# A change to a kernel

A Trainium2 kernel in Tile. Each change is traced through the code before it is run; then its result is given, and at the end why.

## The inputs

From the reference program:

~~~python
D_MODEL = 2048
BATCH = 1
SEQ = 512
DEPTH = 1
NORM_EPS = 1e-6
N_BRANCH = 4
BRANCH_WIDTH = D_MODEL // 2
NUM_BUCKETS = 32
MAX_DISTANCE = 128
A_QK_DIM = 64
A_V_DIM = 2 * A_QK_DIM
A_HEADS = BRANCH_WIDTH // A_V_DIM
A_WIDTH = A_HEADS * A_V_DIM
Q_BLOCK = 128
B_HEAD_DIM = 64
B_HEADS = BRANCH_WIDTH // B_HEAD_DIM
B_KV_HEADS = B_HEADS // 4
B_WIDTH = B_HEADS * B_HEAD_DIM
WINDOW = 128
C_HEAD_DIM = 64
C_HEADS = BRANCH_WIDTH // C_HEAD_DIM
C_WIDTH = C_HEADS * C_HEAD_DIM
C_GROUPS = 2
C_STATE = 128
C_CONV = 4
CHUNK = 128
C_CONV_CH = C_WIDTH + 2 * C_GROUPS * C_STATE
D_WIDTH = BRANCH_WIDTH
D_CONV = 31
IN_SPLITS = (
    2 * A_HEADS * A_QK_DIM, 2 * A_HEADS * A_QK_DIM, A_WIDTH, A_WIDTH,
    B_WIDTH, B_KV_HEADS * B_HEAD_DIM, B_KV_HEADS * B_HEAD_DIM, B_WIDTH,
    C_CONV_CH, C_HEADS, C_WIDTH,
    2 * D_WIDTH, D_WIDTH,
    N_BRANCH * D_MODEL,
)
N_IN = sum(IN_SPLITS)
kernel_name = "hybrid_diffattn_swa_ssd_conformer"
_first_inputs = setup_inputs
~~~

The reference program's inputs, by name, type and shape:

~~~text
x: float32 [1, 512, 2048]
norm_w: float32 [1, 2048]
w_in: float32 [1, 2048, 20496]
diff_lambda: float32 [1, 4, 64]
diff_subln_w: float32 [1, 128]
swa_sinks: float32 [1, 16]
ssd_conv_w: float32 [1, 4, 1536]
ssd_conv_b: float32 [1, 1536]
ssd_dt_bias: float32 [1, 16]
ssd_a_log: float32 [1, 16]
ssd_d: float32 [1, 16]
ssd_norm_w: float32 [1, 1024]
conf_conv_w: float32 [1, 31, 1024]
conf_conv_b: float32 [1, 1024]
conf_ln_w: float32 [1, 1024]
conf_ln_b: float32 [1, 1024]
w_branch: float32 [1, 4, 1024, 2048]
w_out: float32 [1, 2048, 2048]
rel_bias: float32 [32, 24]
final_norm_w: float32 [2048]
~~~

## The kernel

This version passes the check below.

~~~python
import math
from contextlib import ExitStack
import numpy as np
import concourse.bass as bass
import concourse.tile as tile
from concourse import mybir
from concourse._compat import with_exitstack
from concourse.masks import make_identity, make_upper_triangular
F32 = mybir.dt.float32
F32R = mybir.dt.float32r
BF16 = mybir.dt.bfloat16
AF = mybir.ActivationFunctionType
ALU = mybir.AluOpType
AX = mybir.AxisListType
PSUM = bass.MemoryType.PSUM
DRAM = bass.MemoryType.DRAM
P = 128
S = 512
D = 2048
NT = S // P
KT = D // P
BW = 1024
NB = BW // P
EPS = 1e-6
BIG = -1e30
LAM_INIT = 0.8 - 0.6 * math.exp(-0.3 * 0)
AQ, AK, AV, AG = 0, 1024, 2048, 3072
BQ, BK, BV, BG = 4096, 5120, 5376, 5632
CX, CB, CC = 6656, 7680, 7936
CDT, CZ = 8192, 8208
DV, DGT, DG = 9232, 10256, 11280
MG = 12304
GLA = 4
DLAG = 2
PLA = 6
def build_sequence():
    seq = []
    def proj(col):
        for half in range(2):
            seq.append(("p", col, half))
    def gates(br):
        def gate(c):
            proj(MG + br * D + c * P)
        for c in range(GLA):
            gate(c)
        for c in range(KT):
            seq.append(("u", br, c))
            if c + GLA < KT:
                gate(c + GLA)
    for g in range(2):
        proj(CB + g * P)
        proj(CC + g * P)
        for j in range(4):
            proj(CX + (g * 4 + j) * P)
        for j in range(4):
            proj(CZ + (g * 4 + j) * P)
    gates(2)
    for c in range(NB + DLAG):
        if c < NB:
            proj(DV + c * P)
            proj(DGT + c * P)
        if c >= DLAG:
            proj(DG + (c - DLAG) * P)
    gates(3)
    for h in range(8):
        proj(AQ + h * P)
        proj(AK + h * P)
        proj(AV + h * P)
        proj(AG + h * P)
    gates(0)
    for j in range(2):
        proj(BK + j * P)
        proj(BV + j * P)
    for j in range(8):
        proj(BQ + j * P)
        proj(BG + j * P)
    gates(1)
    for eb in range(3):
        for k2 in range(KT // 2):
            seq.append(("o", eb * S, k2 * 2, 2, S))
    for eh in range(2):
        for k4 in range(KT // 4):
            seq.append(("o", 3 * S + eh * 256, k4 * 4, 4, 256))
    return seq
@with_exitstack
def hybrid_trunk(ctx, tc, x, norm_w, w_in, diff_lambda, diff_subln_w, swa_sinks, ssd_conv_w,
                 ssd_conv_b, ssd_dt_bias, ssd_a_log, ssd_d, ssd_norm_w, conf_conv_w, conf_conv_b,
                 conf_ln_w, conf_ln_b, w_branch, w_out, rel_bias, final_norm_w, onehot, ext, out,
                 dbg=None):
    nc = tc.nc
    V, A, G, T = nc.vector, nc.scalar, nc.gpsimd, nc.tensor
    const = ctx.enter_context(tc.tile_pool(name="const", bufs=1))
    hp = ctx.enter_context(tc.tile_pool(name="hp", bufs=4))
    mp = ctx.enter_context(tc.tile_pool(name="mp", bufs=4))
    yp = ctx.enter_context(tc.tile_pool(name="yp", bufs=NB))
    wp = ctx.enter_context(tc.tile_pool(name="wp", bufs=3))
    tp = ctx.enter_context(tc.tile_pool(name="tp", bufs=12))
    sp = ctx.enter_context(tc.tile_pool(name="sp", bufs=4))
    ps = ctx.enter_context(tc.tile_pool(name="ps", bufs=1, space=PSUM))
    dram = ctx.enter_context(tc.tile_pool(name="dram", bufs=1, space=DRAM))
    def acc_tile():
        return ps.tile([P, S], F32, tag="acc", bufs=3, name="acc")
    def tr_tile():
        return ps.tile([P, S], F32, tag="tr", bufs=2, name="tr")
    def s_tile(m):
        return ps.tile([P, S], F32, tag=f"s{m}", name=f"s{m}")
    def o_tile():
        return ps.tile([P, S], F32, tag="o", name="o")
    def tmp(n=S):
        return tp.tile([P, 544], F32, tag="t", name="t")[:, :n]
    def keep(tag):
        return yp.tile([P, S], F32, tag=tag, name="keep_" + tag)
    def split(src, hi, lo):
        A.copy(hi, src)
        V.tensor_tensor(lo, src, hi.bitcast(F32), op=ALU.subtract)
    xt = []
    for t in range(NT):
        xx = mp.tile([P, D], F32, tag="m", name="xt")
        nc.sync.dma_start(xx, x[0, t * P:(t + 1) * P, :])
        xt.append(xx)
    nw4 = keep("yh")
    nc.scalar.dma_start(nw4[:4], bass.AP(norm_w.tensor, norm_w.offset, [[S, 4], [1, S]]))
    ident = const.tile([P, P], F32, name="ident")
    make_identity(nc, ident)
    mhalf = const.tile([P, 8], F32, name="mhalf")
    G.memset(mhalf, -0.5)
    tri = const.tile([P, P], F32, name="tri")
    anti = const.tile([P, P], F32, name="anti")
    ones = const.tile([P, P], F32, name="ones")
    rows = const.tile([P, 3, P], F32, name="rows")
    def pow_rstd(dst, src, n, scale):
        u = sp.tile([P, 8], F32, tag="pw", name="pw")
        V.tensor_scalar(u[:, :n], src, scale, EPS, op0=ALU.mult, op1=ALU.add)
        G.tensor_tensor(dst, u[:, :n], mhalf[:, :n], op=ALU.pow)
    nwb = []
    for r in range(4):
        pt = tr_tile() if r % 2 == 0 else s_tile(r // 2)
        T.matmul(pt, lhsT=ident[:4, r:r + 1].to_broadcast([4, P]), rhs=nw4[:4, :], start=True, stop=True)
        w = keep("yh")
        A.copy(w, pt)
        nwb.append(w)
    hhq = [hp.tile([P, 4, S], F32R, tag="hh", name="hh") for _ in range(4)]
    hlq = [hp.tile([P, 4, S], F32R, tag="hl", name="hl") for _ in range(4)]
    hh = [hhq[k // 4][:, k % 4, :] for k in range(KT)]
    hl = [hlq[k // 4][:, k % 4, :] for k in range(KT)]
    ssq = const.tile([P, NT, 2], F32, name="ssq")
    sst = const.tile([P, NT], F32, name="sst")
    rst = const.tile([P, NT], F32, name="rst")
    banks = [acc_tile, acc_tile, acc_tile, lambda: s_tile(0), lambda: s_tile(1), tr_tile, tr_tile, o_tile]
    for t in range(NT):
        for c in range(2):
            junk = tp.tile([P, 1088], BF16, tag="t", name="junk")[:, :2 * S]
            A.activation(junk, xt[t][:, c * 2 * S:(c + 1) * 2 * S], AF.Square, accum_out=ssq[:, t, c:c + 1])
        V.tensor_tensor(sst[:, t:t + 1], ssq[:, t, 0:1], ssq[:, t, 1:2], op=ALU.add)
        pow_rstd(rst[:, t:t + 1], sst[:, t:t + 1], 1, 1.0 / D)
        dg = tmp(P)
        V.tensor_scalar(dg, ident, rst[:, t:t + 1], None, op0=ALU.mult)
        for c in range(4):
            xw = keep("yl")
            (G if c == 3 else V).tensor_tensor(xw, xt[t][:, c * S:(c + 1) * S], nwb[c], op=ALU.mult)
            pt = banks[(t * 4 + c) % 8]()
            for b in range(4):
                T.matmul(pt[:, b * P:(b + 1) * P], lhsT=xw[:, b * P:(b + 1) * P], rhs=dg, start=True, stop=True)
            ptv = pt.rearrange("p (k r) -> p k r", k=4)
            hi = hhq[c][:, :, t * P:(t + 1) * P]
            A.copy(hi, ptv)
            V.tensor_tensor(hlq[c][:, :, t * P:(t + 1) * P], ptv, hi.bitcast(F32), op=ALU.subtract)
    make_upper_triangular(nc, tri, 1.0, True)
    G.memset(anti, 0.0)
    G.affine_select(anti, anti, [[1, P]], ALU.not_equal, 1.0, base=-(P - 1), channel_multiplier=1)
    G.memset(ones, 1.0)
    def bcast_row(ap, n, name, src=None):
        t = const.tile([P, n], F32, name=name)
        G.dma_start(t, bass.AP(ap.tensor, ap.offset, [[0, P], [1, n]]))
        return t
    VR = [("cb", ssd_conv_b, 12), ("fb", conf_conv_b, 8), ("lw", conf_ln_w, 8),
          ("lb", conf_ln_b, 8), ("sn", ssd_norm_w, 8), ("sl", diff_subln_w, 1), ("cw", ssd_conv_w, 48)]
    base, off = 0, {}
    for nm, ap, n in VR:
        G.dma_start(rows[base:base + n, 0, :], bass.AP(ap.tensor, ap.offset, [[P, n], [1, P]]))
        off[nm] = base
        base += n
    NV = base
    for a in range(2):
        G.dma_start(rows[:124, 1 + a, :],
                    bass.AP(conf_conv_w.tensor, conf_conv_w.offset + a * 124 * P, [[P, 124], [1, P]]))
    cols = const.tile([P, NV + 248], F32, name="cols")
    pt = tr_tile()
    T.transpose(pt[:, :NV], rows[:NV, 0, :], ident[:NV, :NV])
    for a in range(2):
        T.transpose(pt[:, (a + 1) * P:(a + 1) * P + 124], rows[:124, 1 + a, :], ident[:124, :124])
    V.tensor_copy(cols[:, :NV], pt[:, :NV])
    for a in range(2):
        V.tensor_copy(cols[:, NV + a * 124:NV + (a + 1) * 124], pt[:, (a + 1) * P:(a + 1) * P + 124])
    def col(nm, i):
        return cols[:, off[nm] + i:off[nm] + i + 1]
    seq = build_sequence()
    w_in_v = w_in[0].rearrange("(k p) n -> p k n", p=P)
    w_br_v = w_branch[0].rearrange("b (k p) n -> b p k n", p=P)
    w_out_v = w_out[0].rearrange("(k p) n -> p k n", p=P)
    pieces = {}
    last_w = []
    state = {"made": 0, "used": 0}
    def make_piece(i):
        key = seq[i]
        late = False
        if key[0] == "p":
            _, a, b = key
            src, sh = w_in_v[:, b * 8:(b + 1) * 8, a:a + P], [P, 8, P]
        elif key[0] == "u":
            _, a, b = key
            src, sh = w_br_v[a, :, :, b * P:(b + 1) * P], [P, 8, P]
        else:
            _, e0, k0, nk, ne = key
            src, sh = w_out_v[:, k0:k0 + nk, e0:e0 + ne], [P, nk, ne]
            late = e0 == 3 * S + 256
        raw = wp.tile(sh, F32, tag="wr", name="wr")
        nc.sync.dma_start(raw, src)
        if late:
            if not last_w:
                for _ in range(4):
                    last_w.append(mp.tile([P, 2, 4, 256], F32R, tag="m", name="last_w"))
            hi, lo = last_w[key[2] // 4][:, 0], last_w[key[2] // 4][:, 1]
        else:
            hi = wp.tile(sh, F32R, tag="wh", name="wh")
            lo = wp.tile(sh, F32R, tag="wl", name="wl")
        A.copy(hi, raw)
        V.tensor_tensor(lo, raw, hi.bitcast(F32), op=ALU.subtract)
        pieces[i] = (hi, lo)
    def next_piece(key):
        i = state["used"]
        assert seq[i] == key, (seq[i], key)
        state["used"] += 1
        while state["made"] < min(len(seq), i + PLA + 1):
            make_piece(state["made"])
            state["made"] += 1
        return pieces.pop(i)
    def gemm(acc, keys, xs):
        n = 0
        last = len(keys) * 8 - 1
        for key in keys:
            wh, wl = next_piece(key)
            for k in range(8):
                xh, xl = xs[n]
                T.matmul(acc, lhsT=wh[:, k, :], rhs=xh, start=(n == 0), stop=False)
                T.matmul(acc, lhsT=wh[:, k, :], rhs=xl, start=False, stop=False)
                T.matmul(acc, lhsT=wl[:, k, :], rhs=xh, start=False, stop=(n == last))
                n += 1
    hx = list(zip(hh, hl))
    def proj(c):
        acc = acc_tile()
        gemm(acc, [("p", c, 0), ("p", c, 1)], hx)
        return acc
    def silu_of(acc, dst):
        sg = tmp()
        A.activation(sg, acc, AF.Sigmoid)
        V.tensor_tensor(dst, acc, sg, op=ALU.mult)
    merged = [None] * KT
    def gates(br, ys, first):
        sgs = {}
        def gate(c):
            acc = proj(MG + br * D + c * P)
            sg = tmp()
            A.activation(sg, acc, AF.Sigmoid)
            sgs[c] = sg
        for c in range(GLA):
            gate(c)
        for c in range(KT):
            acc = acc_tile()
            gemm(acc, [("u", br, c)], ys)
            if first:
                if c % 4 == 0:
                    merged[c // 4] = mp.tile([P, 4, S], F32, tag="m", name="merged")
                V.tensor_tensor(merged[c // 4][:, c % 4, :], acc, sgs.pop(c), op=ALU.mult)
            else:
                u = tmp()
                V.tensor_tensor(u, acc, sgs.pop(c), op=ALU.mult)
                m = merged[c // 4][:, c % 4, :]
                G.tensor_tensor(m, m, u, op=ALU.add)
            if c + GLA < KT:
                gate(c + GLA)
    def y_pair():
        return (yp.tile([P, S], F32R, tag="yh", name="yh"), yp.tile([P, S], F32R, tag="yl", name="yl"))
    def dump(nm, ys):
        if dbg is not None and nm in dbg:
            for c, (hi, lo) in enumerate(ys):
                t = tmp()
                V.tensor_tensor(t, hi.bitcast(F32), lo.bitcast(F32), op=ALU.add)
                nc.sync.dma_start(dbg[nm][c * P:(c + 1) * P, :], t)
    def row_of_tokens(cols4):
        pt = tr_tile()
        for t in range(NT):
            T.matmul(pt[:, t * P:(t + 1) * P], lhsT=cols4[:, t:t + 1].to_broadcast([P, P]), rhs=ident,
                     start=True, stop=True)
        return pt
    alog = bcast_row(ssd_a_log, 16, "alog")
    dtb = bcast_row(ssd_dt_bias, 16, "dtb")
    drow = bcast_row(ssd_d, 16, "drow")
    neg_a = const.tile([P, 16], F32, name="neg_a")
    dcol = const.tile([P, 8], F32, name="dcol")
    dt = const.tile([P, 4, 16], F32, name="dt")
    acum = const.tile([P, 64], F32, name="acum")
    cdec = const.tile([P, 4, 16], F32, name="cdec")
    sdec = const.tile([P, 4, 16], F32, name="sdec")
    acum_d = dram.tile([64, P], F32, name="acum_d")
    def load_dt():
        raw = tmp(KT * 16).rearrange("p (k c) -> p k c", k=KT)
        G.dma_start(raw, w_in_v[:, :, CDT:CDT + 16])
        w = mp.tile([P, KT, P], F32R, tag="m", name="dtw")
        A.copy(w[:, :, 0:16], raw)
        V.tensor_tensor(w[:, :, 16:32], raw, w[:, :, 0:16].bitcast(F32), op=ALU.subtract)
        A.copy(w[:, :, 32:P].rearrange("p k (c n) -> p k c n", n=16), raw.unsqueeze(2).to_broadcast([P, KT, 6, 16]))
        return w
    def do_dt(w):
        acc = acc_tile()
        for k in range(KT):
            T.matmul(acc, lhsT=w[:, k, :], rhs=hh[k], start=(k == 0), stop=False)
            T.matmul(acc, lhsT=w[:, k, :], rhs=hl[k], start=False, stop=(k == KT - 1))
        draw = tmp()
        V.tensor_copy(draw[:32], acc[:32])
        pt = tr_tile()
        for t in range(NT):
            T.transpose(pt[:, t * 32:(t + 1) * 32], draw[:32, t * P:(t + 1) * P], ident[:32, :32])
        ptv = pt[:, :P].rearrange("p (t c) -> p t c", t=NT)
        lo = tmp(64).rearrange("p (t c) -> p t c", t=NT)
        V.tensor_copy(lo, ptv[:, :, 16:32])
        v = tmp(64).rearrange("p (t c) -> p t c", t=NT)
        V.tensor_tensor(v, ptv[:, :, 0:16], lo, op=ALU.add)
        V.tensor_tensor(v, v, dtb.unsqueeze(1).to_broadcast([P, NT, 16]), op=ALU.add)
        nabs = tmp(64).rearrange("p (t c) -> p t c", t=NT)
        V.tensor_scalar(nabs, v, -1.0, None, op0=ALU.mult)
        V.tensor_tensor(nabs, nabs, v, op=ALU.min)
        u = tmp(64).rearrange("p (t c) -> p t c", t=NT)
        A.activation(u, nabs, AF.Exp)
        den = tmp(64).rearrange("p (t c) -> p t c", t=NT)
        V.tensor_scalar(den, u, 2.0, None, op0=ALU.add)
        V.reciprocal(den, den)
        s1 = u
        V.tensor_tensor(s1, u, den, op=ALU.mult)
        s2 = den
        V.tensor_tensor(s2, s1, s1, op=ALU.mult)
        pl = nabs
        V.tensor_scalar(pl, s2, 2.0 / 17, 2.0 / 15, op0=ALU.mult, op1=ALU.add)
        for n in (13, 11, 9, 7, 5, 3, 1):
            V.tensor_tensor(pl, pl, s2, op=ALU.mult)
            V.tensor_scalar(pl, pl, 2.0 / n, None, op0=ALU.add)
        V.tensor_tensor(pl, pl, s1, op=ALU.mult)
        V.tensor_scalar(v, v, 0.0, None, op0=ALU.max)
        V.tensor_tensor(dt, v, pl, op=ALU.add)
        A.activation(neg_a, alog, AF.Exp)
        V.tensor_scalar(neg_a, neg_a, -1.0, None, op0=ALU.mult)
        da = tmp(64).rearrange("p (t c) -> p t c", t=NT)
        V.tensor_tensor(da, dt, neg_a.unsqueeze(1).to_broadcast([P, NT, 16]), op=ALU.mult)
        daf = da.rearrange("p t c -> p (t c)")
        pt = tr_tile()
        T.matmul(pt[:, 0:64], lhsT=tri, rhs=daf, start=True, stop=True)
        T.matmul(pt[:, 64:128], lhsT=ones, rhs=daf, start=True, stop=True)
        V.tensor_copy(acum, pt[:, 0:64])
        A.activation(cdec.rearrange("p t c -> p (t c)"), pt[:, 64:128], AF.Exp)
        sd = sdec.rearrange("p t c -> p (t c)")
        V.tensor_tensor(sd, pt[:, 64:128], acum, op=ALU.subtract)
        A.activation(sd, sd, AF.Exp)
        pt = tr_tile()
        T.transpose(pt[:64, :P], acum, ident)
        at = tmp(P)
        V.tensor_copy(at[:64], pt[:64, :P])
        G.dma_start(acum_d, at[:64])
        dv = drow.rearrange("p (c h) -> p c h", h=2)
        for hf in range(2):
            V.tensor_copy(dcol[hf * 64:(hf + 1) * 64, :], dv[hf * 64:(hf + 1) * 64, :, hf])
    def conv4(acc, ch, dst):
        pad = tmp(S + 3)
        G.memset(pad[:, 0:3], 0.0)
        A.copy(pad[:, 3:], acc)
        c = tmp()
        V.tensor_scalar(c, pad[:, 0:S], col("cw", ch), col("cb", ch), op0=ALU.mult, op1=ALU.add)
        for j in range(1, 4):
            V.scalar_tensor_tensor(c, pad[:, j:j + S], col("cw", j * 12 + ch), c, op0=ALU.mult, op1=ALU.add)
        sg = tmp()
        A.activation(sg, c, AF.Sigmoid)
        V.tensor_tensor(dst, c, sg, op=ALU.mult)
    ys_c = []
    dtw = load_dt()
    for g in range(2):
        bT, cT = tmp(), tmp()
        conv4(proj(CB + g * P), 8 + g, bT)
        conv4(proj(CC + g * P), 10 + g, cT)
        xT = []
        for j in range(4):
            xj = keep("yh")
            conv4(proj(CX + (g * 4 + j) * P), g * 4 + j, xj)
            xT.append(xj)
        if g == 0:
            do_dt(dtw)
        dtg = dt[:, :, g * 8:(g + 1) * 8]
        xdt = mp.tile([P, NT, S], F32, tag="m", name="xdt")
        xdec = mp.tile([P, NT, S], F32, tag="m", name="xdec")
        for j in range(4):
            pt = tr_tile()
            for t in range(NT):
                T.transpose(pt[:, t * P:(t + 1) * P], xT[j][:, t * P:(t + 1) * P], ident)
            V.tensor_tensor(xdt[:, :, j * P:(j + 1) * P].rearrange("p t (h d) -> p t h d", h=2),
                            pt.rearrange("p (t h d) -> p t h d", t=NT, h=2),
                            dtg[:, :, 2 * j:2 * j + 2].unsqueeze(3).to_broadcast([P, NT, 2, 64]), op=ALU.mult)
        for t in range(NT - 1):
            G.tensor_tensor(xdec[:, t, :].rearrange("p (h d) -> p h d", h=8),
                            xdt[:, t, :].rearrange("p (h d) -> p h d", h=8),
                            sdec[:, t, g * 8:(g + 1) * 8].unsqueeze(2).to_broadcast([P, 8, 64]), op=ALU.mult)
        btok = tmp(3 * P)
        pt = tr_tile()
        for t in range(NT - 1):
            T.transpose(pt[:, t * P:(t + 1) * P], bT[:, t * P:(t + 1) * P], ident)
        A.copy(btok, pt[:, :3 * P])
        prev = [None] * NT
        for t in range(NT - 1):
            st = s_tile(t % 2)
            T.matmul(st, lhsT=btok[:, t * P:(t + 1) * P], rhs=xdec[:, t, :], start=True, stop=True)
            pv = tmp()
            if t == 0:
                V.tensor_copy(pv, st)
            else:
                V.tensor_tensor(pv.rearrange("p (h d) -> p h d", h=8),
                                prev[t].rearrange("p (h d) -> p h d", h=8),
                                cdec[:, t, g * 8:(g + 1) * 8].unsqueeze(2).to_broadcast([P, 8, 64]), op=ALU.mult)
                V.tensor_tensor(pv, pv, st, op=ALU.add)
            prev[t + 1] = pv
        sz = []
        for j in range(4):
            z = keep("yl")
            silu_of(proj(CZ + (g * 4 + j) * P), z)
            sz.append(z)
        for t in range(NT):
            se = mp.tile([P, 2, 8, P], F32, tag="m", name="se")
            row = se[:, 1]
            G.dma_start(row, bass.AP(acum_d.tensor, acum_d.offset + (t * 16 + g * 8) * P,
                                     [[0, P], [P, 8], [1, P]]))
            for h in range(8):
                i = t * 16 + g * 8 + h
                V.tensor_scalar(se[:, 0, h, :], row[:, h, :], acum[:, i:i + 1], 0.0,
                                op0=ALU.subtract, op1=ALU.min)
            A.activation(se[:, 0], se[:, 0], AF.Exp)
            pc = tr_tile()
            T.matmul(pc[:, :P], lhsT=bT[:, t * P:(t + 1) * P], rhs=cT[:, t * P:(t + 1) * P],
                     start=True, stop=True)
            cbm = tmp(P)
            V.tensor_tensor(cbm, pc[:, :P], tri, op=ALU.mult)
            V.tensor_tensor(se[:, 0], se[:, 0], cbm.unsqueeze(1).to_broadcast([P, 8, P]), op=ALU.mult)
            if t > 0:
                A.activation(row, row, AF.Exp)
                G.tensor_tensor(row, row, cT[:, t * P:(t + 1) * P].unsqueeze(1).to_broadcast([P, 8, P]),
                                op=ALU.mult)
            po = o_tile()
            for h in range(8):
                j, hf = h // 2, h % 2
                o = po[hf * 64:(hf + 1) * 64, j * P:(j + 1) * P]
                T.matmul(o, lhsT=xdt[:, t, h * 64:(h + 1) * 64], rhs=se[:, 0, h, :],
                         start=True, stop=(t == 0))
                if t > 0:
                    T.matmul(o, lhsT=prev[t][:, h * 64:(h + 1) * 64], rhs=row[:, h, :],
                             start=False, stop=True)
            for j in range(4):
                xj = xT[j][:, t * P:(t + 1) * P]
                V.scalar_tensor_tensor(xj, xj, dcol[:, g * 4 + j:g * 4 + j + 1], po[:, j * P:(j + 1) * P],
                                       op0=ALU.mult, op1=ALU.add)
        sqs = tmp()
        for j in range(4):
            V.tensor_tensor(xT[j], xT[j], sz[j], op=ALU.mult)
            if j == 0:
                A.activation(sqs, xT[j], AF.Square)
            else:
                sq = tmp()
                A.activation(sq, xT[j], AF.Square)
                G.tensor_tensor(sqs, sqs, sq, op=ALU.add)
        pt = tr_tile()
        for t in range(NT):
            T.matmul(pt[:, t:t + 1], lhsT=sqs[:, t * P:(t + 1) * P], rhs=ones[:, 0:1], start=True, stop=True)
        rs = sp.tile([P, 8], F32, tag="rs", name="rs")
        pow_rstd(rs[:, :4], pt[:, :4], 4, 1.0 / 512)
        rb = row_of_tokens(rs)
        for j in range(4):
            y = tmp()
            V.scalar_tensor_tensor(y, xT[j], col("sn", g * 4 + j), rb, op0=ALU.mult, op1=ALU.mult)
            yh, yl = y_pair()
            split(y, yh, yl)
            ys_c.append((yh, yl))
    dump("c", ys_c)
    gates(2, ys_c, True)
    cv, sgd = [], []
    csum = const.tile([P, S], F32, name="csum")
    for c in range(NB + DLAG):
        if c < NB:
            vacc = proj(DV + c * P)
            gacc = proj(DGT + c * P)
            pad = tmp(S + 30)
            G.memset(pad[:, 0:30], 0.0)
            sg = tmp()
            A.activation(sg, gacc, AF.Sigmoid)
            V.tensor_tensor(pad[:, 30:], vacc, sg, op=ALU.mult)
            y = keep("yl")
            V.tensor_scalar(y, pad[:, 0:S], cols[:, NV + c:NV + c + 1], col("fb", c), op0=ALU.mult, op1=ALU.add)
            for j in range(1, 31):
                V.scalar_tensor_tensor(y, pad[:, j:j + S], cols[:, NV + j * 8 + c:NV + j * 8 + c + 1], y,
                                       op0=ALU.mult, op1=ALU.add)
            if c == 0:
                G.tensor_copy(csum, y)
            else:
                G.tensor_tensor(csum, csum, y, op=ALU.add)
            cv.append(y)
        if c >= DLAG:
            sg = keep("yh")
            silu_of(proj(DG + (c - DLAG) * P), sg)
            sgd.append(sg)
    pm = s_tile(0)
    T.matmul(pm, lhsT=ones, rhs=csum, start=True, stop=True)
    mean = tmp()
    A.activation(mean, pm, AF.Copy, scale=1.0 / BW)
    for c in range(NB):
        (G if c % 3 == 2 else V).tensor_tensor(cv[c], cv[c], mean, op=ALU.subtract)
        if c == 0:
            A.activation(csum, cv[c], AF.Square)
        else:
            sq = tmp()
            A.activation(sq, cv[c], AF.Square)
            V.tensor_tensor(csum, csum, sq, op=ALU.add)
    pt = tr_tile()
    for t in range(NT):
        T.matmul(pt[:, t:t + 1], lhsT=csum[:, t * P:(t + 1) * P], rhs=ones[:, 0:1], start=True, stop=True)
    rs = sp.tile([P, 8], F32, tag="rs", name="rs")
    pow_rstd(rs[:, :4], pt[:, :4], 4, 1.0 / BW)
    rb = row_of_tokens(rs)
    rbs = const.tile([P, S], F32, name="rbs")
    A.copy(rbs, rb)
    ys_d = []
    for c in range(NB):
        u = tmp()
        V.tensor_tensor(u, cv[c], rbs, op=ALU.mult)
        s2 = tmp()
        A.activation(s2, u, AF.Sigmoid, bias=col("lb", c), scale=col("lw", c))
        A.activation(u, u, AF.Identity, bias=col("lb", c), scale=col("lw", c))
        G.tensor_tensor(s2, s2, sgd[c], op=ALU.mult)
        V.tensor_tensor(u, u, s2, op=ALU.mult)
        yh, yl = y_pair()
        split(u, yh, yl)
        ys_d.append((yh, yl))
    dump("d", ys_d)
    gates(3, ys_d, False)
    rel = const.tile([P, 24], F32, name="rel")
    G.dma_start(rel[:32], rel_bias)
    G.dma_start(rel[32:34], ext)
    vec_d = dram.tile([24, 640], F32, name="vec_d")
    for a in range(2):
        n = 512 if a == 0 else 128
        oh = tmp(n)
        G.dma_start(oh[:34], onehot[:, a * 512:a * 512 + n])
        pt = tr_tile()
        T.matmul(pt[:24, :n], lhsT=rel[:34], rhs=oh[:34], start=True, stop=True)
        vb = tmp(n)
        V.tensor_copy(vb[:24], pt[:24, :n])
        G.dma_start(vec_d[:, a * 512:a * 512 + n], vb[:24])
    def reversed_blocks(ap):
        (ps_, pn), (st, _) = ap.ap
        return bass.AP(ap.tensor, ap.offset + st * (P - 1), [[ps_, pn], [st * P, NT], [-st, P]])
    def scaled_queries(acc):
        q = tmp()
        A.activation(q.rearrange("p (t r) -> p t r", t=NT), reversed_blocks(acc), AF.Copy, scale=0.125)
        return q
    def toeplitz(dst, head, start, n):
        G.dma_start(dst, bass.AP(vec_d.tensor, vec_d.offset + head * 640 + start, [[1, P], [1, n]]))
    dl = const.tile([P, 256], F32, name="dl")
    G.dma_start(dl, bass.AP(diff_lambda.tensor, diff_lambda.offset, [[0, P], [1, 256]]))
    dlv = dl.rearrange("p (m a d) -> p m a d", m=2, a=2)
    lp = const.tile([P, 2, 64], F32, name="lp")
    V.tensor_tensor(lp, dlv[:, :, 0, :], dlv[:, :, 1, :], op=ALU.mult)
    l2 = const.tile([P, 2], F32, name="l2")
    V.tensor_reduce(l2, lp, axis=AX.X, op=ALU.add)
    A.activation(l2, l2, AF.Exp)
    nlam = const.tile([P, 1], F32, name="nlam")
    V.tensor_tensor(nlam, l2[:, 1:2], l2[:, 0:1], op=ALU.subtract)
    V.tensor_scalar(nlam, nlam, -LAM_INIT, None, op0=ALU.add)
    slw = const.tile([P, 1], F32, name="slw")
    V.tensor_scalar(slw, col("sl", 0), 1.0 - LAM_INIT, None, op0=ALU.mult)
    ys_a = []
    for h in range(8):
        tb = tmp()
        toeplitz(tb, h, 0, S)
        kT, vT, vtok = tmp(), tmp(), tmp()
        qT = scaled_queries(proj(AQ + h * P))
        A.copy(kT, proj(AK + h * P))
        A.copy(vT, proj(AV + h * P))
        sg = keep("yl")
        silu_of(proj(AG + h * P), sg)
        pt = tr_tile()
        for t in range(NT):
            T.transpose(pt[:, t * P:(t + 1) * P], vT[:, t * P:(t + 1) * P], ident)
        A.copy(vtok, pt)
        po = o_tile()
        ss = sp.tile([P, 8], F32, tag="ss", name="ss")
        for i in range(NT):
            n = (i + 1) * P
            mx = sp.tile([P, 2], F32, tag="mx", name="mx")
            sm = sp.tile([P, 2], F32, tag="sm", name="sm")
            pr = []
            for m in range(2):
                pm = s_tile(m)
                T.matmul(pm[:, :n], lhsT=qT[m * 64:(m + 1) * 64, i * P:(i + 1) * P],
                         rhs=kT[m * 64:(m + 1) * 64, :n], start=True, stop=True)
                p = tmp()
                V.tensor_tensor_reduce(p[:, :n], pm[:, :n], tb[:, (3 - i) * P:(3 - i) * P + n], 1.0, -3e38,
                                       ALU.add, ALU.max, mx[:, m:m + 1])
                pr.append(p)
            V.tensor_scalar(mx, mx, -1.0, None, op0=ALU.mult)
            for m in range(2):
                A.activation(pr[m][:, :n], pr[m][:, :n], AF.Exp, bias=mx[:, m:m + 1],
                             accum_out=sm[:, m:m + 1])
            V.reciprocal(sm, sm)
            V.tensor_tensor(sm[:, 1:2], sm[:, 1:2], nlam, op=ALU.mult)
            V.tensor_scalar(pr[1][:, :n], pr[1][:, :n], sm[:, 1:2], None, op0=ALU.mult)
            V.scalar_tensor_tensor(pr[0][:, :n], pr[0][:, :n], sm[:, 0:1], pr[1][:, :n],
                                   op0=ALU.mult, op1=ALU.add)
            pt = tr_tile()
            for b in range(i + 1):
                T.transpose(pt[:, b * P:(b + 1) * P], pr[0][:, b * P:(b + 1) * P], ident)
            aT = tmp()
            A.copy(aT[:, :n], pt[:, :n])
            for b in range(i + 1):
                T.matmul(po[:, i * P:(i + 1) * P], lhsT=aT[:, b * P:(b + 1) * P],
                         rhs=vtok[:, b * P:(b + 1) * P], start=(b == 0), stop=(b == i))
        on = tmp()
        for i in range(NT):
            A.activation(on[:, i * P:(i + 1) * P], po[:, i * P:(i + 1) * P], AF.Square,
                         accum_out=ss[:, i:i + 1])
        rs = sp.tile([P, 8], F32, tag="rs", name="rs")
        pow_rstd(rs[:, :4], ss[:, :4], 4, 1.0 / P)
        V.tensor_tensor(on.rearrange("p (t e) -> p t e", t=NT), po.rearrange("p (t e) -> p t e", t=NT),
                        rs[:, :4].unsqueeze(2).to_broadcast([P, NT, P]), op=ALU.mult)
        pt = tr_tile()
        for t in range(NT):
            T.matmul(pt[:, t * P:(t + 1) * P], lhsT=on[:, t * P:(t + 1) * P], rhs=anti, start=True, stop=True)
        y = tmp()
        V.scalar_tensor_tensor(y, pt, slw, sg, op0=ALU.mult, op1=ALU.mult)
        yh, yl = y_pair()
        split(y, yh, yl)
        ys_a.append((yh, yl))
    dump("a", ys_a)
    gates(0, ys_a, False)
    sink = bcast_row(swa_sinks, 16, "sink")
    kd, vt = [], []
    for j in range(2):
        kacc = proj(BK + j * P)
        for m in range(2):
            kk = keep("yh")
            A.copy(kk[0:64], kacc[m * 64:(m + 1) * 64])
            V.tensor_copy(kk[64:128], kacc[m * 64:(m + 1) * 64])
            kd.append(kk)
        vT = tmp()
        A.copy(vT, proj(BV + j * P))
        pt = tr_tile()
        for t in range(NT):
            T.transpose(pt[:, t * P:(t + 1) * P], vT[:, t * P:(t + 1) * P], ident)
        vk = keep("yh")
        A.copy(vk, pt)
        vt.append(vk)
    ys_b = []
    for j in range(8):
        tb = tmp()
        for m in range(2):
            toeplitz(tb[:, m * 256:(m + 1) * 256], 8 + 2 * j + m, 256, 256)
        qT = scaled_queries(proj(BQ + j * P))
        sg = keep("yl")
        silu_of(proj(BG + j * P), sg)
        kv = j // 2
        kk, vk, vo = kd[kv], vt[kv // 2], (kv % 2) * 64
        po = o_tile()
        for n in range(NT):
            nb = 1 if n == 0 else 2
            nk = nb * P
            k0 = (n + 1 - nb) * P
            mx = sp.tile([P, 2], F32, tag="mx", name="mx")
            sm = sp.tile([P, 2], F32, tag="sm", name="sm")
            es = sp.tile([P, 2], F32, tag="es", name="es")
            p = tmp()
            for m in range(2):
                pm = s_tile(m)
                T.matmul(pm[:, :nk], lhsT=qT[m * 64:(m + 1) * 64, n * P:(n + 1) * P],
                         rhs=kk[m * 64:(m + 1) * 64, k0:k0 + nk], start=True, stop=True)
                V.tensor_tensor_reduce(p[:, m * 256:m * 256 + nk], pm[:, :nk],
                                       tb[:, (m + 1) * 256 - nk:(m + 1) * 256], 1.0, -3e38,
                                       ALU.add, ALU.max, mx[:, m:m + 1])
            V.tensor_tensor(mx, mx, sink[:, 2 * j:2 * j + 2], op=ALU.max)
            V.tensor_tensor(es, sink[:, 2 * j:2 * j + 2], mx, op=ALU.subtract)
            V.tensor_scalar(mx, mx, -1.0, None, op0=ALU.mult)
            for m in range(2):
                pp = p[:, m * 256:m * 256 + nk]
                A.activation(pp, pp, AF.Exp, bias=mx[:, m:m + 1], accum_out=sm[:, m:m + 1])
            A.activation(es, es, AF.Exp)
            V.tensor_tensor(sm, sm, es, op=ALU.add)
            V.reciprocal(sm, sm)
            for m in range(2):
                pp = p[:, m * 256:m * 256 + nk]
                V.tensor_scalar(pp, pp, sm[:, m:m + 1], None, op0=ALU.mult)
            pt = tr_tile()
            for m in range(2):
                for b in range(nb):
                    T.matmul(pt[:, (m * nb + b) * P:(m * nb + b + 1) * P],
                             lhsT=p[:, m * 256 + b * P:m * 256 + (b + 1) * P], rhs=anti, start=True, stop=True)
            pT = tmp()
            A.copy(pT[:, :2 * nk], pt[:, :2 * nk])
            for m in range(2):
                for b in range(nb):
                    kb = k0 // P + b
                    T.matmul(po[m * 64:(m + 1) * 64, n * P:(n + 1) * P],
                             lhsT=vk[:, kb * P + vo:kb * P + vo + 64],
                             rhs=pT[:, (m * nb + b) * P:(m * nb + b + 1) * P],
                             start=(b == 0), stop=(b == nb - 1))
        y = tmp()
        V.tensor_tensor(y, po, sg, op=ALU.mult)
        yh, yl = y_pair()
        split(y, yh, yl)
        ys_b.append((yh, yl))
    dump("b", ys_b)
    gates(1, ys_b, False)
    fw = []
    for eb in range(4):
        f = tmp()
        G.dma_start(f, bass.AP(final_norm_w.tensor, final_norm_w.offset + eb * S, [[0, P], [1, S]]))
        fw.append(f)
    mq = []
    for q in range(4):
        mq.append((hp.tile([P, 4, S], F32R, tag="hh", name="mh"), hp.tile([P, 4, S], F32R, tag="hl", name="ml")))
    for c in range(KT):
        split(merged[c // 4][:, c % 4, :], mq[c // 4][0][:, c % 4, :], mq[c // 4][1][:, c % 4, :])
    fs = const.tile([P, NT, 5], F32, name="fs")
    res = {}
    def out_mms(acc, k, t, wh, wl):
        mh = mq[k // 4][0][:, k % 4, t * P:(t + 1) * P]
        ml = mq[k // 4][1][:, k % 4, t * P:(t + 1) * P]
        T.matmul(acc, lhsT=mh, rhs=wh, start=(k == 0), stop=False)
        T.matmul(acc, lhsT=mh, rhs=wl, start=False, stop=False)
        T.matmul(acc, lhsT=ml, rhs=wh, start=False, stop=(k == KT - 1))
    def out_block(acc, t, eb, e1, n, i):
        r = res[t, eb][:, e1:e1 + n]
        V.tensor_tensor(r, r, acc, op=ALU.add)
        j = tmp(n)
        A.activation(j, r, AF.Square, accum_out=fs[:, t, i:i + 1])
        G.tensor_tensor(r, r, fw[eb][:, e1:e1 + n], op=ALU.mult)
    for eb in range(4):
        for t in range(NT):
            r = keep("yh" if t < 2 else "yl")
            nc.scalar.dma_start(r, x[0, t * P:(t + 1) * P, eb * S:(eb + 1) * S])
            res[t, eb] = r
    for eb in range(3):
        accs = [banks[(eb % 2) * 4 + t]() for t in range(NT)]
        for k2 in range(KT // 2):
            wh, wl = next_piece(("o", eb * S, k2 * 2, 2, S))
            for b in range(2):
                for t in range(NT):
                    out_mms(accs[t], k2 * 2 + b, t, wh[:, b, :], wl[:, b, :])
        for t in range(NT):
            out_block(accs[t], t, eb, 0, S, eb)
    accs = [banks[4 + t]() for t in range(NT)]
    for k4 in range(KT // 4):
        wh, wl = next_piece(("o", 3 * S, k4 * 4, 4, 256))
        for b in range(4):
            for t in range(NT):
                out_mms(accs[t][:, :256], k4 * 4 + b, t, wh[:, b, :], wl[:, b, :])
    for t in range(NT):
        out_block(accs[t][:, :256], t, 3, 0, 256, 3)
    ws = [next_piece(("o", 3 * S + 256, k4 * 4, 4, 256)) for k4 in range(KT // 4)]
    for t in range(NT):
        acc = banks[t]()
        for k in range(KT):
            out_mms(acc[:, :256], k, t, ws[k // 4][0][:, k % 4, :], ws[k // 4][1][:, k % 4, :])
        out_block(acc[:, :256], t, 3, 256, 256, 4)
        fq = sp.tile([P, 1], F32, tag="fq", name="fq")
        fr = sp.tile([P, 1], F32, tag="fr", name="fr")
        V.tensor_reduce(fq, fs[:, t, :], axis=AX.X, op=ALU.add)
        pow_rstd(fr, fq, 1, 1.0 / D)
        for eb in range(4):
            r = res[t, eb]
            if eb % 2 == 0:
                A.activation(r, r, AF.Copy, scale=fr)
            else:
                V.tensor_scalar(r, r, fr, None, op0=ALU.mult)
            (nc.sync if eb % 2 else nc.scalar).dma_start(out[0, t * P:(t + 1) * P, eb * S:(eb + 1) * S], r)
_INS = ["x", "norm_w", "w_in", "diff_lambda", "diff_subln_w", "swa_sinks", "ssd_conv_w", "ssd_conv_b",
        "ssd_dt_bias", "ssd_a_log", "ssd_d", "ssd_norm_w", "conf_conv_w", "conf_conv_b", "conf_ln_w",
        "conf_ln_b", "w_branch", "w_out", "rel_bias", "final_norm_w"]
_OUTS = [((1, 512, 2048), "float32")]
def shape_constants():
    buckets, exact, far = 32, 16, 128
    oh = np.zeros((34, 640), np.float32)
    for v in range(640):
        d = 511 - v
        if d < 0:
            oh[32, v] = 1.0
            continue
        if d < exact:
            b = d
        else:
            b = min(exact + int(math.log(d / exact) / math.log(far / exact) * (buckets - exact)), buckets - 1)
        oh[b, v] = 1.0
        if d >= 128:
            oh[33, v] = 1.0
    ext = np.zeros((2, 24), np.float32)
    ext[0, :] = BIG
    ext[1, 8:] = BIG
    return {"onehot": oh, "ext": ext}
def kernel(**inputs):
    import concourse.bacc as _bacc
    from concourse.bass_utils import run_bass_kernel_spmd as _run
    nc = _bacc.Bacc("TRN2", target_bir_lowering=False, num_devices=1)
    arrays, args = {}, []
    given = {n: np.ascontiguousarray(inputs[n]) for n in _INS}
    given.update(shape_constants())
    for name, a in given.items():
        arrays[f"in_{name}_dram"] = a
        args.append(nc.dram_tensor(f"in_{name}_dram", a.shape, mybir.dt.from_np(a.dtype), kind="ExternalInput").ap())
    for i, (shape, dtype) in enumerate(_OUTS):
        dt = mybir.dt.from_np(np.dtype(dtype))
        args.append(nc.dram_tensor(f"out_{i}_dram", shape, dt, kind="ExternalOutput").ap())
    with tile.TileContext(nc) as tc:
        hybrid_trunk(tc, *args)
    r = _run(nc, [arrays], core_ids=[0])
    return r.results[0]["out_0_dram"]
~~~

## The check

Each version is built for the chip and then run in the instruction-level simulator with its race detector on. The run must end, and the outputs must be finite and agree with the reference within bounds. A version can fail by a data race, a semaphore race, a deadlock, NaN or inf, wrong values, a read of memory that it has not written, or a refusal by the build. The simulator fills memory that was never written with NaN and refuses most reads of bytes that still belong to an earlier tile. Tile gives a tile its slot at its first write; tiles of one tag take their slots in the order in which the code first writes them, while other ready work may be reordered; a deadlock over slots is found when the kernel is built. The race detector takes semaphore waits and drains, with what follows from them, as order. Queue order serves between TensorE's matmuls and transposes, except in the row-tile case below; on another engine it does not order a compute instruction's write after an earlier compute instruction's read, whatever the distance. It also counts as data races, when nothing orders them, two engines on one PSUM bank and 32-partition quadrant, reads included; two matmuls from different row tiles of one tiling mode into one bank and quadrant; and two Pool instructions in which different Q7 cores both read or both write the same 16 partitions, the cores being counted from each operand's start partition. A wait on an engine's compute instruction covers its earlier compute instructions. Most reads of SBUF or PSUM bytes last written under another tensor's name are refused, padding included.

## Change 1, to the kernel above

~~~diff
--- before.py
+++ after.py
@@ -63,9 +63,11 @@
             proj(DG + (c - DLAG) * P)
     gates(3)
     for h in range(8):
+        if h % 4 == 0:
+            for k2 in range(KT // 2):
+                seq.append(("v", AV + h * P, k2 * 2, 2, S))
         proj(AQ + h * P)
         proj(AK + h * P)
-        proj(AV + h * P)
         proj(AG + h * P)
     gates(0)
     for j in range(2):
@@ -94,7 +96,7 @@
     mp = ctx.enter_context(tc.tile_pool(name="mp", bufs=4))
     yp = ctx.enter_context(tc.tile_pool(name="yp", bufs=NB))
     wp = ctx.enter_context(tc.tile_pool(name="wp", bufs=3))
-    tp = ctx.enter_context(tc.tile_pool(name="tp", bufs=12))
+    tp = ctx.enter_context(tc.tile_pool(name="tp", bufs=9))
     sp = ctx.enter_context(tc.tile_pool(name="sp", bufs=4))
     ps = ctx.enter_context(tc.tile_pool(name="ps", bufs=1, space=PSUM))
     dram = ctx.enter_context(tc.tile_pool(name="dram", bufs=1, space=DRAM))
@@ -110,6 +112,8 @@
         return tp.tile([P, 544], F32, tag="t", name="t")[:, :n]
     def keep(tag):
         return yp.tile([P, S], F32, tag=tag, name="keep_" + tag)
+    def hold(dt=F32):
+        return tp.tile([P, S], dt, tag="hd", bufs=6, name="hd")
     def split(src, hi, lo):
         A.copy(hi, src)
         V.tensor_tensor(lo, src, hi.bitcast(F32), op=ALU.subtract)
@@ -127,7 +131,7 @@
     tri = const.tile([P, P], F32, name="tri")
     anti = const.tile([P, P], F32, name="anti")
     ones = const.tile([P, P], F32, name="ones")
-    rows = const.tile([P, 3, P], F32, name="rows")
+    rows = tmp(3 * P).rearrange("p (a b) -> p a b", a=3)
     def pow_rstd(dst, src, n, scale):
         u = sp.tile([P, 8], F32, tag="pw", name="pw")
         V.tensor_scalar(u[:, :n], src, scale, EPS, op0=ALU.mult, op1=ALU.add)
@@ -212,8 +216,8 @@
             src, sh = w_br_v[a, :, :, b * P:(b + 1) * P], [P, 8, P]
         else:
             _, e0, k0, nk, ne = key
-            src, sh = w_out_v[:, k0:k0 + nk, e0:e0 + ne], [P, nk, ne]
-            late = e0 == 3 * S + 256
+            src, sh = (w_in_v if key[0] == "v" else w_out_v)[:, k0:k0 + nk, e0:e0 + ne], [P, nk, ne]
+            late = key[0] == "o" and e0 == 3 * S + 256
         raw = wp.tile(sh, F32, tag="wr", name="wr")
         nc.sync.dma_start(raw, src)
         if late:
@@ -260,7 +264,7 @@
         sgs = {}
         def gate(c):
             acc = proj(MG + br * D + c * P)
-            sg = tmp()
+            sg = hold()
             A.activation(sg, acc, AF.Sigmoid)
             sgs[c] = sg
         for c in range(GLA):
@@ -486,7 +490,7 @@
     dump("c", ys_c)
     gates(2, ys_c, True)
     cv, sgd = [], []
-    csum = const.tile([P, S], F32, name="csum")
+    csum = hold()
     for c in range(NB + DLAG):
         if c < NB:
             vacc = proj(DV + c * P)
@@ -528,7 +532,7 @@
     rs = sp.tile([P, 8], F32, tag="rs", name="rs")
     pow_rstd(rs[:, :4], pt[:, :4], 4, 1.0 / BW)
     rb = row_of_tokens(rs)
-    rbs = const.tile([P, S], F32, name="rbs")
+    rbs = hold()
     A.copy(rbs, rb)
     ys_d = []
     for c in range(NB):
@@ -560,16 +564,38 @@
     def reversed_blocks(ap):
         (ps_, pn), (st, _) = ap.ap
         return bass.AP(ap.tensor, ap.offset + st * (P - 1), [[ps_, pn], [st * P, NT], [-st, P]])
-    def scaled_queries(acc):
-        q = tmp()
-        A.activation(q.rearrange("p (t r) -> p t r", t=NT), reversed_blocks(acc), AF.Copy, scale=0.125)
-        return q
+    def halves(m):
+        return slice(m * 64, (m + 1) * 64), slice((1 - m) * 64, (2 - m) * 64)
+    def queries(acc, at):
+        qs = []
+        for m in range(2):
+            own, other = halves(at[m])
+            q = tmp()
+            A.activation(q[own].rearrange("p (t r) -> p t r", t=NT), reversed_blocks(acc[halves(m)[0]]),
+                         AF.Copy, scale=0.125)
+            t = hold(F32R)
+            A.copy(t[own], q[own])
+            V.tensor_tensor(t[other], q[own], t[own].bitcast(F32), op=ALU.subtract)
+            qs.append(t)
+        return qs
+    def keys(acc, kk, klo):
+        k = tmp()
+        A.copy(k, acc)
+        for m in range(2):
+            own, other = halves(m)
+            A.copy(kk[m][own], k[own])
+            G.tensor_scalar(kk[m][other], k[own], 1.0, None, op0=ALU.mult)
+            V.tensor_tensor(klo[own], k[own], kk[m][own].bitcast(F32), op=ALU.subtract)
+    def scores(dst, qs, at, i, kk, klo, k0, n):
+        own = halves(at)[0]
+        T.matmul(dst[:, :n], lhsT=qs[:, i * P:(i + 1) * P], rhs=kk[:, k0:k0 + n], start=True, stop=False)
+        T.matmul(dst[:, :n], lhsT=qs[own, i * P:(i + 1) * P], rhs=klo[own, k0:k0 + n], start=False, stop=True)
     def toeplitz(dst, head, start, n):
         G.dma_start(dst, bass.AP(vec_d.tensor, vec_d.offset + head * 640 + start, [[1, P], [1, n]]))
-    dl = const.tile([P, 256], F32, name="dl")
+    dl = tmp(256)
     G.dma_start(dl, bass.AP(diff_lambda.tensor, diff_lambda.offset, [[0, P], [1, 256]]))
     dlv = dl.rearrange("p (m a d) -> p m a d", m=2, a=2)
-    lp = const.tile([P, 2, 64], F32, name="lp")
+    lp = tmp(128).rearrange("p (m d) -> p m d", m=2)
     V.tensor_tensor(lp, dlv[:, :, 0, :], dlv[:, :, 1, :], op=ALU.mult)
     l2 = const.tile([P, 2], F32, name="l2")
     V.tensor_reduce(l2, lp, axis=AX.X, op=ALU.add)
@@ -581,18 +607,33 @@
     V.tensor_scalar(slw, col("sl", 0), 1.0 - LAM_INIT, None, op0=ALU.mult)
     ys_a = []
     for h in range(8):
-        tb = tmp()
+        tb = tp.tile([P, S], F32, tag="tb", bufs=2, name="tb")
         toeplitz(tb, h, 0, S)
-        kT, vT, vtok = tmp(), tmp(), tmp()
-        qT = scaled_queries(proj(AQ + h * P))
-        A.copy(kT, proj(AK + h * P))
-        A.copy(vT, proj(AV + h * P))
+        if h % 4 == 0:
+            accs = [banks[t]() for t in (0, 1, 2, 5)]
+            for k2 in range(KT // 2):
+                wh, wl = next_piece(("v", AV + h * P, k2 * 2, 2, S))
+                for b in range(2):
+                    k = k2 * 2 + b
+                    for t in range(NT):
+                        xh, xl = (hx[k][i][:, t * P:(t + 1) * P] for i in range(2))
+                        T.matmul(accs[t], lhsT=xh, rhs=wh[:, b, :], start=(k == 0), stop=False)
+                        T.matmul(accs[t], lhsT=xh, rhs=wl[:, b, :], start=False, stop=False)
+                        T.matmul(accs[t], lhsT=xl, rhs=wh[:, b, :], start=False, stop=(k == KT - 1))
+            vtoks = [keep("yh") for _ in range(4)]
+            for t in range(NT):
+                for e in range(4):
+                    vd, vs = vtoks[e][:, t * P:(t + 1) * P], accs[t][:, e * P:(e + 1) * P]
+                    if t % 2 == 0:
+                        A.copy(vd, vs)
+                    else:
+                        V.tensor_copy(vd, vs)
+        vtok = vtoks[h % 4]
+        qs = queries(proj(AQ + h * P), (0, 1))
+        kk, klo = [hold(F32R), hold(F32R)], hold(F32R)
+        keys(proj(AK + h * P), kk, klo)
         sg = keep("yl")
         silu_of(proj(AG + h * P), sg)
-        pt = tr_tile()
-        for t in range(NT):
-            T.transpose(pt[:, t * P:(t + 1) * P], vT[:, t * P:(t + 1) * P], ident)
-        A.copy(vtok, pt)
         po = o_tile()
         ss = sp.tile([P, 8], F32, tag="ss", name="ss")
         for i in range(NT):
@@ -602,8 +643,7 @@
             pr = []
             for m in range(2):
                 pm = s_tile(m)
-                T.matmul(pm[:, :n], lhsT=qT[m * 64:(m + 1) * 64, i * P:(i + 1) * P],
-                         rhs=kT[m * 64:(m + 1) * 64, :n], start=True, stop=True)
+                scores(pm, qs[m], m, i, kk[m], klo, 0, max(n, 256))
                 p = tmp()
                 V.tensor_tensor_reduce(p[:, :n], pm[:, :n], tb[:, (3 - i) * P:(3 - i) * P + n], 1.0, -3e38,
                                        ALU.add, ALU.max, mx[:, m:m + 1])
@@ -646,12 +686,9 @@
     sink = bcast_row(swa_sinks, 16, "sink")
     kd, vt = [], []
     for j in range(2):
-        kacc = proj(BK + j * P)
-        for m in range(2):
-            kk = keep("yh")
-            A.copy(kk[0:64], kacc[m * 64:(m + 1) * 64])
-            V.tensor_copy(kk[64:128], kacc[m * 64:(m + 1) * 64])
-            kd.append(kk)
+        kk, klo = [yp.tile([P, S], F32R, tag="yh", name="kk") for _ in range(2)], hold(F32R)
+        keys(proj(BK + j * P), kk, klo)
+        kd += [(kk[m], klo) for m in range(2)]
         vT = tmp()
         A.copy(vT, proj(BV + j * P))
         pt = tr_tile()
@@ -662,14 +699,15 @@
         vt.append(vk)
     ys_b = []
     for j in range(8):
-        tb = tmp()
+        tb = tp.tile([P, S], F32, tag="tb", bufs=2, name="tb")
         for m in range(2):
             toeplitz(tb[:, m * 256:(m + 1) * 256], 8 + 2 * j + m, 256, 256)
-        qT = scaled_queries(proj(BQ + j * P))
+        kv = j // 2
+        at = kv % 2
+        qs = queries(proj(BQ + j * P), (at, at))
         sg = keep("yl")
         silu_of(proj(BG + j * P), sg)
-        kv = j // 2
-        kk, vk, vo = kd[kv], vt[kv // 2], (kv % 2) * 64
+        (kk, klo), vk, vo = kd[kv], vt[kv // 2], at * 64
         po = o_tile()
         for n in range(NT):
             nb = 1 if n == 0 else 2
@@ -681,8 +719,7 @@
             p = tmp()
             for m in range(2):
                 pm = s_tile(m)
-                T.matmul(pm[:, :nk], lhsT=qT[m * 64:(m + 1) * 64, n * P:(n + 1) * P],
-                         rhs=kk[m * 64:(m + 1) * 64, k0:k0 + nk], start=True, stop=True)
+                scores(pm, qs[m], at, n, kk, klo, min(k0, 256), 256)
                 V.tensor_tensor_reduce(p[:, m * 256:m * 256 + nk], pm[:, :nk],
                                        tb[:, (m + 1) * 256 - nk:(m + 1) * 256], 1.0, -3e38,
                                        ALU.add, ALU.max, mx[:, m:m + 1])
~~~

### Trace

1. Hunks in order.
- `build_sequence`: eight `"v"` keys of shape [2, 512] at h=0 and h=4; the per-head `proj(AV…)` keys go.
- `tp` drops from 12 to 9 slots. `hold` adds tag `hd` with 6 slots of 2048 B.
- `rows`, `dl` and `lp` move from `const` to tag `t`; `csum`, `rbs` and the gate sigmoids move to `hd`.
- `make_piece` reads `w_in_v` for `"v"`, and `late` is limited to `"o"`.
- `queries`, `keys` and `scores` replace `scaled_queries` and the plain F32 score matmuls.
- Branch A: tag `tb` (2 slots), a four-bank V projection, `vtoks` in tag `yh`. The V transpose is removed.
- Branch B: `kk` is F32R in `yh`, `klo` is in `hd`, and scores are always 256 columns.

2. Does SBUF still fit? Bytes per partition:
- `const`: ident, tri, anti and ones 2048, cols (93+248)*4 = 1364, and small tiles, about 5200 with padding.
- `hp` 2*4*8192 = 65536; `mp` 32768; `yp` 2*8*2048 = 32768; `wp` 9*4096 = 36864; `sp` about 1024.
- `tp` 9*2176 + 6*2048 + 2*2048 = 19584 + 12288 + 4096 = 35968.

The total is about 210130. The Trainium skill's SBUF page gives about 208 KiB usable. Roughly 2.8 KB remain, so it fits narrowly. PSUM tags are unchanged at 3+2+1+1+1 = 8 banks.

3. Sequence assertion. At h=0 the list has eight `("v", AV, k2*2, 2, S)`, then AQ, AK, AG. The code consumes the eight pieces first, then `proj(AQ)`, `proj(AK)`, `proj(AG)`. At h=1 only AQ, AK and AG appear in both. At h=4 the column is AV+512, the next four heads. The piece shape [P,2,512] is 4096 B, the same slot as [P,8,128].

4. V projection values. `accs[t]` is lhsT = `hx[k][i][:, t*P:…]` against `wh[:, b, :]`, giving tokens by 512 channels. Group k=0 starts and k=15 ends with the xl term. `vtoks[e][:, t*P…]` takes `accs[t][:, e*P…]`, token block t for head e, the layout formerly reached by transpose. Banks 0,1,2,5 are three `acc` and one `tr`, all distinct. Even t goes to ScalarE and odd t to VectorE, so the two engines evacuate different banks.

5. Can `yh` with 8 slots jam? After `gates(3)` the `ys_d` tiles are released. Heads 0–3: four vtoks plus yh0..yh3, eight. At head 4 the old vtoks have had their last read in `po` matmuls of heads 0–3, so four slots are free for the new ones, full again. yh4 is written in `split(y…)` after head 4's `po` has finished reading vtok 4, which frees a slot. At head 7 the same holds for the last. With slots taken from the free ones, the order closes.

6. `yh` in branch B keeps its old counts: four kk and two vk, then eight outputs. At j=6, yh0–5, kk3 and vk1 fill eight, so yh6 waits for j=7's attention. What must j=7 have first? q tiles, p and pT in `t`, qs in `hd`, `tb`; none needs yh6. In `yl`, sg7 follows yl6, but it is needed only for y7. Held in `t` meanwhile: y6 and the sigmoid, leaving seven of nine. In `hd` klo0 and klo1 hold two, leaving four for qs. `tb` has two slots and j=6's is released. It proceeds.

7. `hd` elsewhere. Gates: four live ahead, and `gate(c + GLA)` comes after `sgs.pop(c)`, so four or five of six. csum lives alone until rbs; then two. Head h in A: two qs, two kk, one klo, five; head h+1's second qs waits for head h's score matmuls, which come earlier in code. No cycle.

8. Tag `t` with nine. The densest place is branch C: bT, cT, three prev, plus a sigmoid or cbm, about seven. In `do_dt`: bT, cT, lo, v, nabs, u, den, seven at most. At the end: four fw plus j. It suffices.

9. Score arithmetic. In `queries`, t[own] is q_hi and t[other] is q_lo; in `keys`, kk[own] and kk[other] are both k_hi. The first matmul over 128 rows gives q_hi·k_hi + q_lo·k_hi; the second adds q_hi·klo over `own`. For B, kd[kv] has m = kv%2 = `at`, so own halves agree. Only q_lo·k_lo is lost, negligible. With n=128, 256 columns are computed, all of kk written; B uses starts 0, 0, 128, 256 and reads `[:nk]` correctly.

10. Unwritten bytes: q is written only in `own`, and only `q[own]` is read. t and kk are filled in both halves; klo is filled by m=0 and m=1. `rows` reads stay inside 93 and 124 partitions, which the DMAs wrote.

11. Operand legality. `V.tensor_tensor(t[other], q[own], t[own]…)` has both inputs in one quadrant; the shifted output moves by 64, like the old `kk[64:128]` copy. GpSimd's `tensor_scalar` touches SBUF only; its shift by 64 is a new form, and the Trainium skill does not say it is refused.

12. Pool core overlap: m=0 reads k[0:64] and writes kk[0][64:128]; m=1 reads k[64:128] and writes kk[1][0:64], both with cores 0–3, on disjoint partitions. Could a full-width Pool access, with cores 4–7 on partitions 64–127, be unordered? A `t` slot later read by Pool is first rewritten by VectorE, which waits for the earlier read. csum's `hd` bytes pass through ScalarE gate tiles before kk. Waits separate those uses of reused bytes; Pool accesses to other bytes are not covered by this.

13. Row tiles: in A, s0 sees half 0 and s1 half 1. In B both banks use `at`; between a change of `at`, VectorE reads the bank before the next start. The 128-row and 64-row matmuls are different tiling modes in one TensorE queue. No conflict follows.

14. Weighing. No fault was reached. The riskiest new access is the partition-shifted Pool write `G.tensor_scalar(kk[m][other], k[own], …)`, closed by its same-core disjoint halves and by the score matmul waiting on it. Residual risks are Pool core overlap and the narrow space. The forecast is a pass.

Verdict before the run: it passes the check (chance of passing: 70 in 100).

### Result

The version passed the check.

## Why change 1 passed

A near version deadlocked:

~~~text
DeadlockException: Deadlock detected!
Tile yh_9627 (needed by I-9629, InstTensorCopy from kernel.py::118) is waiting for a slot of tag 'yh' (without tag= or offset=, a tile's tag is its name) of pool 'yp' (bufs=8); all of that tag's slots are held by keep_yh_9284, keep_yh_9286, keep_yh_9288, keep_yh_9290, yh_8011, yh_8352, yh_8693, yh_9034.
Tile acc_10118 (needed by I-10125, InstMatmult from kernel.py::249) is waiting for a slot of tag 'acc' (without tag= or offset=, a tile's tag is its name) of pool 'ps' (bufs=3); all of that tag's slots are held by acc_10048, acc_9777, acc_9974.
[cut]
~~~

From that version to this one (the hunks that bear on the fault; 5 others are left out):

~~~diff
--- before.py
+++ after.py
@@ -621,12 +621,13 @@
                         T.matmul(accs[t], lhsT=xh, rhs=wl[:, b, :], start=False, stop=False)
                         T.matmul(accs[t], lhsT=xl, rhs=wh[:, b, :], start=False, stop=(k == KT - 1))
-            vtok = []
+            vtoks = [keep("yh") for _ in range(4)]
             for t in range(NT):
-                vv = keep("yh")
-                if t % 2 == 0:
-                    A.copy(vv, accs[t])
-                else:
-                    V.tensor_copy(vv, accs[t])
-                vtok.append(vv)
+                for e in range(4):
+                    vd, vs = vtoks[e][:, t * P:(t + 1) * P], accs[t][:, e * P:(e + 1) * P]
+                    if t % 2 == 0:
+                        A.copy(vd, vs)
+                    else:
+                        V.tensor_copy(vd, vs)
+        vtok = vtoks[h % 4]
         qs = queries(proj(AQ + h * P), (0, 1))
         kk, klo = [hold(F32R), hold(F32R)], hold(F32R)
@@ -664,5 +665,5 @@
             for b in range(i + 1):
                 T.matmul(po[:, i * P:(i + 1) * P], lhsT=aT[:, b * P:(b + 1) * P],
-                         rhs=vtok[b][:, (h % 4) * P:(h % 4 + 1) * P], start=(b == 0), stop=(b == i))
+                         rhs=vtok[:, b * P:(b + 1) * P], start=(b == 0), stop=(b == i))
         on = tmp()
         for i in range(NT):
~~~

The weakest place is tag `yh` with 8 slots in branch A. The outputs in `ys_a` stay live until `gates(0, ys_a, False)`, and the V tiles now share the tag. Heads 0–3 leave four outputs. The tiles made at h=4 take the other four slots, so head 4's output needs one of those to end first.

Here `vtok = vtoks[h % 4]`, and the matmul reads `rhs=vtok[:, b * P:(b + 1) * P]`. Each tile serves one head and is last read in that head's `po` matmuls, before `split(y, yh, yl)`. Every head frees one slot and takes one; head 7 fills the eighth.

The near version kept one tile per token block and read `vtok[b][:, (h % 4) * P:…]`. All four tiles were therefore needed until head 7. The message matches: `yh_9627` waits, and the slots are held by `keep_yh_9284`, `9286`, `9288`, `9290` and by four outputs, `yh_8011` to `yh_9034`. Four keeps numbered after the fourth output make the waiter head 4's. The `acc` wait is likely a consequence; the message is cut.

The deciding rule is that a tile keeps its slot until all its accessors are done. It comes from Tile's slot handling and the message. The build found this deadlock, so no program existed for a chip.

The trace in hindsight. Step 5 decided it, with the same count the near version's message shows; step 14 nevertheless named the Pool write as the riskiest access. Its "Heads 0–3: four vtoks plus yh0..yh3, eight" overcounts: each of those tiles is last read before its head's output is written, so four slots are held through heads 0–3, and the tag first fills at h=4.

Step 6: "klo0 and klo1 hold two, leaving four for qs". At j=7 only `klo1` is live, because `klo0` serves kv 0 and 1 and is last read at j=3; five remain.

Step 7: "then two". The last read of `csum` is the matmul feeding `rs`, `rb` and then `rbs`, so one.

Step 12: "first rewritten by VectorE". Pool also reads `k`, written by ScalarE in `A.copy(k, acc)`, and `fw`, written by a DMA; those writes still separate the uses.

Step 13's claim about tiling modes rested on a guess. The pass settles the build's acceptance of the shifted Pool write and the space sum, for this checker only; on a chip, not run.

To carry over. When operands move into a tag that also holds results kept for a later phase, count at each result's first write which operand tiles have had their last read. Splitting by consumer can free a slot per step where splitting by producer holds them all to the end.
